# A change to a kernel

A Trainium2 kernel in raw Bass. Each change is traced through the code before it is run; then its result is given, and at the end why.

## The inputs

From the reference program:

~~~python
D_MODEL = 1024
BATCH = 1
SEQ = 256
DEPTH = 2
N_A_LAYERS = DEPTH // 2
N_B_LAYERS = DEPTH - N_A_LAYERS
MLSTM_HEADS = 4
MLSTM_INNER = 2 * D_MODEL
MLSTM_HEAD_DIM = MLSTM_INNER // MLSTM_HEADS
CONV_WIDTH = 4
MLSTM_CHUNK = 128
ATTN_HEADS = 16
ATTN_HEAD_DIM = D_MODEL // ATTN_HEADS
MOBA_BLOCK = 256
MOBA_TOPK = 3
MOBA_QCHUNK = 32
N_EXPERTS = 16
N_GROUPS = 4
EXPERTS_PER_GROUP = N_EXPERTS // N_GROUPS
MOE_TOPK = 2
D_FF_EXPERT = 512
MOE_ROW_BLOCK = 256
DEEPNORM_ALPHA = (2.0 * DEPTH) ** 0.25
DEEPNORM_BETA = (8.0 * DEPTH) ** -0.25
LN_EPS = 1e-5
N_MOD_PER_LAYER = 6
D_FF = 2816
FFN_RESID = 0.5
EPS = 1e-6
GM_WIDTH = 512
GM_GROUPS = 4
GM_GROUP_DIM = GM_WIDTH // GM_GROUPS
GM_CHUNK = 128
MLA_HEADS = 8
MLA_Q_RANK = 384
MLA_KV_RANK = 256
MLA_NOPE = 64
MLA_ROPE = 32
MLA_QK_DIM = MLA_NOPE + MLA_ROPE
MLA_V = 64
MLA_WIDTH = MLA_HEADS * MLA_V
ROPE_THETA = 10000.0
Q_BLOCK = 128
SSD_HEADS = 8
SSD_HEAD_DIM = 64
SSD_INNER = SSD_HEADS * SSD_HEAD_DIM
SSD_GROUPS = 2
def setup_inputs(seed=0):
    out = dict(first_inputs(seed))
    for name, value in second_inputs(seed + 1).items():
        if name != "x":
            out[name + "_2"] = value
    return out
def setup_inputs(seed=0):
    import zlib
    import numpy as np
    out = dict(_drawn_inputs(seed))
    spreads = {}
    factors = {'a_gn_g': 8.0,
     'a_skip': 8.0,
     'gm_v_norm_2': 7.39,
     'mla_q_norm_2': 8.0,
     'mla_kv_norm_2': 5.56,
     'mla_q_gain_2': 8.0,
     'mla_k_gain_2': 8.0,
     'ssd_conv_b_2': 3.019}
    for name, (base, spread) in spreads.items():
        noise = np.random.default_rng([zlib.crc32(name.encode()), seed]).standard_normal(out[name].shape)
        drawn = base * np.exp(spread * noise) if base else spread * noise
        out[name] = __import__('jax').numpy.asarray(drawn.astype(out[name].dtype))
    for name, factor in factors.items():
        out[name] = (out[name] * factor).astype(out[name].dtype)
    return out
~~~

## The kernel

This version passes the check below. Parts that the changes do not touch are left out, as marked.

~~~python
from contextlib import ExitStack
import numpy as np
import concourse.bass as bass
from concourse import mybir
F32 = mybir.dt.float32
F32R = mybir.dt.float32r
I32 = mybir.dt.int32
ALU = mybir.AluOpType
ACT = mybir.ActivationFunctionType
AX = mybir.AxisListType
P = 128
T = 256
TT = T // P
D = 1024
DC = D // P
# ... lines 16 to 27 left out
AH = 16
AD = D // AH
NE = 16
NGRP = 4
# ... lines 32 to 44 left out
SH = 8
# ... lines 46 to 55 left out
WSLOTS = 4
WCOLS = DC * (512 + SH)
ADA_FIRST = 4
ADA_UNITS = (DEPTH * 6 + 2) * D // 512
ADA_MID = 3 * D * 2 // 512
# ... lines 61 to 63 left out
ADA_NORM = {"ln00": [ADA_UNITS - 2, ADA_UNITS - 1, ADA_MID + 4, ADA_MID + 5],
# ... lines 65 to 69 left out
PAIR_UNITS = 6
# ... lines 71 to 89 left out
class Signal:
    def __init__(self, sem):
        self.sem, self.seen = sem, {}
    def upto(self, who, n=1):
        self.seen[who] = self.seen.get(who, 0) + n
        return self.seen[who]
def build(nc, A, out):
    ctx = ExitStack()
    with ctx:
        def sb(name, shape, dt=F32):
            return ctx.enter_context(nc.sbuf_tensor(name, shape, dt))
        def sem(name):
# ... lines 102 to 111 stand in the diff
            pass
        x_hi = sb("x_hi", [P, DC, T])
        with nc.sbuf_tensor("ada_parts", [P, DC * T], F32) as ada_parts:
            pass
        x_lo = sb("x_lo", [P, DC, T])
        with nc.sbuf_tensor("SQ", [P, DC, T], F32) as SQ:
            pass
        sq_lo = sb("sq_lo", [P, DC, T])
# ... lines 120 to 125 left out
        with nc.sbuf_tensor("S_pair", [P, TT, T], F32) as S_pair:
            pass
        neg_st = sb("neg_st", [P, TT, T])
        gap("behind_s", LINES - 64)
        neg_qk = sb("neg_qk", [P, TT, T])
        alibi = sb("alibi", [P, TT, T])
        slot_no = sb("slot_no", [P, SLOTS])
# ... lines 133 to 139 stand in the diff
        gainb = sb("gainb", [P, 2, DEPTH, QK])
        wr = sb("wr", [P, DC, NE])
        wif = H[:, 0:4, :].rearrange("p k t -> p (k t)").rearrange("p (k n) -> p k n", k=DIC)
        bif = sb("bif", [NH, 2])
        brb = sb("brb", [P, NE])
        dtb = sb("dtb", [P, DEPTH, SH])
        alb = sb("alb", [P, DEPTH, SH])
        dsk = sb("dsk", [P, DEPTH, SI // P])
        posi = sb("posi", [P, TT], I32)
# ... lines 149 to 156 stand in the diff
        nrm = sb("nrm", [P, 2, T])
        sm = sb("sm", [P, 540])
        cT = sb("cT", [P, DC])
        with nc.sbuf_tensor("arena", [P, 18904], F32) as arena:
            pass
        with ExitStack() as overlay:
            def part(name, shape):
                return overlay.enter_context(nc.sbuf_tensor(name, shape, F32))
            part("before_y", [P, 5232])
            y_hi, y_lo = (part(name, [P, 4, T]) for name in ("y_hi", "y_lo"))
            part("before_w", [P, 8320 - 7280])
            wt_merge = [part(name, [P, WBUFS, DC * P]) for name in ("wm_hi", "wm_lo")]
        with ExitStack() as overlay:
            part("before_slots", [P, 5728])
            slots4 = part("slots4", [P, TT, 4, SLOTS])[:, :, :, :]
        with ExitStack() as overlay:
            wt_mix = [part(name, [P, 2, DC * P]) for name in ("wx_hi", "wx_lo")]
# ... lines 174 to 179 stand in the diff
        gap("behind_w_lo", LINES - 16)
        h_split = sb("h_split", [P, DC, 2, T])
# ... lines 182 to 188 left out
        def ysum(m):
            return yacc[m // 2][:, (m % 2) * T:(m % 2 + 1) * T]
        def view(off, *shape, parts=P):
            n = int(np.prod(shape))
            v = arena[0:parts, off:off + n]
            if len(shape) == 2:
                return v.rearrange("p (a b) -> p a b", a=shape[0])
            if len(shape) == 3:
                return v.rearrange("p (a b c) -> p a b c", a=shape[0], b=shape[1])
            return v
# ... lines 199 to 213 left out
        w_landed = [sem(f"w_landed{i}") for i in range(WSLOTS)]
# ... lines 215 to 229 left out
        h_ready = Signal(sem("h_ready"))
        h2_ready = Signal(sem("h2_ready"))
# ... lines 232 to 268 left out
        w_hi_ready, w_lo_ready = ([sem(f"{name}_{part}_ready") for name in ("gate", "up", "down")]
# ... lines 270 to 272 left out
        y1_summed = sem("y1_summed")
        sum_done = sem("sum_done")
        part_scattered = sem("part_scattered")
        normed = Signal(sem("normed"))
# ... lines 277 to 286 left out
        flagged = sem("flagged")
        scattered = sem("scattered")
# ... lines 289 to 294 stand in the diff
        prob_ready = Signal(sem("prob_ready"))
        rope_in = Signal(sem("rope_in"))
# ... lines 297 to 320 left out
        def bank_of(name):
            return bank[uses[name] % 4]
        def full(name):
            k = uses[name]
            return bank_full[k % 4], k // 4 + 1
# ... lines 326 to 331 left out
        def moe_slot(l, n):
# ... lines 333 to 337 left out
            return (wring[:, (moe_first[l][0] + j - MOE_AHEAD) % WSLOTS, 0:size],)
# ... lines 339 to 342 left out
            j = n % MOE_SLOTS
            return moe_landed[j], 16 * len(moe_slot(l, n)) * (l * len(range(j, PAIRS * PAIR_UNITS, MOE_SLOTS)) + n // MOE_SLOTS + 1)
# ... lines 345 to 350 stand in the diff
            if k == 2:
                o = m * 2 * cols
                return wring[:, tags.index(tag) % WSLOTS, o:o + 2 * cols].rearrange("p (k n) -> p k n", k=2)
            return wring[:, tags.index(tag) % WSLOTS, 0:k * cols].rearrange("p (k n) -> p k n", k=k)[:, :, m * P:(m + 1) * P]
        def part_tile(lo, phase, q):
            k, cols = split[phase][1][q][2:4]
            n = cols if k == 2 else P
            w = (wt_w_in if phase == "w_in" else wt_mix if "mix" in phase else wt_merge)[lo]
# ... lines 359 to 408 left out
        gbc = view(8192, NE, T)
        gT = view(12288, T, parts=NE)
        sg_o, sgw_o, hid_o = (view(12544 + 256 * i, T) for i in range(3))
        gate_t, mask_t, number_t, gate_o = (
            sm[:, a:a + TT * NE].rearrange("p (n m) -> p n m", n=TT) for a in (0, 304, 336, 200))
# ... lines 414 to 420 stand in the diff
        yA, yB, yC = (view(1024 * i, 4, T) for i in range(3))
        zs = view(10368, 4, T)
# ... lines 423 to 456 left out
        def _(pe):
            mm = nc.tensor.matmul
            def fill(name):
                k = len(uses)
                uses[name] = k
                if k >= 4:
                    pe.wait_ge(bank_drained[k % 4], k // 4)
                return bank[k % 4]
            def filled(name, ins):
                ins.then_inc(bank_full[uses[name] % 4], 1)
            def weights(tag, wait=True):
                u = len(tags)
                tags.append(tag)
                freed.append(None)
                if wait:
                    pe.wait_ge(w_landed[u % WSLOTS], 48 * (u // WSLOTS + 1))
                return wring[:, u % WSLOTS, :]
            def used_by(name):
                freed[-1] = full(name)
            def product(name, w, rhs, fresh=None, part=P):
                b = fill(name)
                n = w.shape[1]
                for k in range(n):
                    if fresh is not None:
                        pe.wait_ge(fresh.sem, fresh.upto("pe"))
                    last = mm(b[0:part, 0:T], w[:, k, :], rhs[:, k, :], start=(k == 0), stop=(k == n - 1))
                filled(name, last)
            def part_product(phase, q, hi, lo, fresh=False):
# ... lines 485 to 487 left out
                for i, (w, x) in enumerate(((0, hi), (1, hi), (0, lo))):
# ... lines 489 to 491 left out
                    for k in range(n):
                        if fresh and i != 1:
                            ready = x_lo_ready if i else x_hi_ready
# ... lines 495 to 498 left out
            def out_product(l, q, hf, m):
# ... lines 500 to 502 left out
                w_hi, w_lo = (part_tile(lo, phase, q) for lo in range(2))
                for a in range(2):
# ... lines 505 to 508 left out
                    for i in range(TT):
                        for n, (x, w) in enumerate(((x_hi, w_hi), (x_hi, w_lo), (x_lo, w_hi))):
                            last = mm(yacc[2 * hf + i][:, :], x[:, k, i * P:(i + 1) * P].bitcast(F32R),
                                      w[:, a, :].bitcast(F32R), start=(k == n == 0), stop=(k == DC - 1 and n == 2),
                                      skip_group_check=True)
# ... lines 514 to 540 left out
            def ada_unit(n):
# ... lines 542 to 550 left out
                for k in range(DC):
                    g = 32 * (k % 4)
                    last = mm(b[g:g + 32, :], cT[:, k:k + 1].broadcast_to([P, 32]), w[:, k, :], start=(k < 4), stop=(k >= DC - 4),
                              skip_group_check=True)
# ... lines 555 to 685 left out
            def layer_norm(tag):
                units = ADA_NORM.get(tag, [])
                if tag == "ln01":
                    ada_unit(units[0])
                column_sums(f"{tag}.mean", X, DC, sum_ready)
                if tag == "ln00":
                    ada_unit(units[0])
                elif tag == "ln01":
                    ada_turn(units[0])
                    ada_unit(units[1])
                column_sums(f"{tag}.var", SQ, DC, squared)
                if tag == "ln00":
                    ada_unit(units[1])
                    ada_turn(units[0])
                elif tag == "ln01":
                    ada_unit(units[2])
                    ada_turn(units[1])
                elif tag == "ln10":
                    ada_unit(units[0])
# ... lines 705 to 729 left out
            def swiglu(tag):
# ... lines 731 to 733 left out
                def up(i, j, fresh=False):
                    for g in range(2):
# ... lines 736 to 740 left out
                        def whole(c, start, stop):
                            return mm(b[:, :], r(w_hi[:, j % 2, g, c * HB:(c + 1) * HB]),
                                      r(h_split[:, c, :, :].rearrange("p a t -> p (a t)")), start=start, stop=stop,
                                      skip_group_check=True)
# ... lines 745 to 841 left out
            def moe(l):
                def gather(q):
                    def tile(k, n, part):
                        b = bank_of(f"moe{l}.xg{q}.{k // 2}")
                        for i in range(TT):
                            last = mm(b[:, (k % 2) * T:(k % 2 + 1) * T], part[:, i, k, :].bitcast(F32R),
                                      slots4[:, i, :, :].rearrange("p e s -> p (e s)").bitcast(F32R),
                                      start=(k % 2 == n == i == 0), stop=(k % 2 == n == 1 and i == TT - 1),
                                      skip_group_check=True)
# ... lines 851 to 886 left out
                def unit(p, n, k):
# ... lines 888 to 899 left out
                def scatter(p):
                    for step in ("S", "d0", "d1"):
                        pe.wait_ge(*drained(f"moe{l}.{step}{p}"))
                    for m in range(DC):
                        if p == PAIRS - 1 and m and m % 2 == 0:
                            last.then_inc(part_scattered, 1)
                        for n, part in enumerate((ye_hi, ye_lo)):
                            last = mm(ysum(m), part[:, m * P:(m + 1) * P].bitcast(F32R), S_e[p % 2].bitcast(F32R),
                                      start=(p == n == 0 and m % 2 == 0), stop=(p == PAIRS - 1 and n == 1 and m % 2 == 1),
                                      skip_group_check=True)
# ... lines 910 to 943 left out
            def general(l, last_uses):
# ... lines 945 to 957 left out
                with pe.Fori(0, NE * (FE // HB)) as i:
# ... lines 959 to 965 left out
                    for m in range(DC):
                        last = mm(ysum(m), wring[:, 2, m * P:(m + 1) * P], hid_o, start=False, stop=False,
                                  skip_group_check=True)
                    last.then_inc(over_down[l], 1)
            def attention(tag, heads, q_of, k_of, v_of, before=None, after=None):
                def scores(h):
                    if before:
                        before(h)
                    b = fill(f"{tag}.s{h}")
                    mm(b[:, 0:P], q_of(h)[:, 0:P], k_of(h)[:, 0:P], start=True, stop=True)
                    filled(f"{tag}.s{h}", mm(b[:, T:2 * T], q_of(h)[:, P:T], k_of(h), start=True, stop=True))
                def turn(h):
                    pe.wait_ge(prob_ready.sem, prob_ready.upto("pe"))
                    b = fill(f"{tag}.p{h}")
                    E = Es[h % 3]
                    nc.tensor.transpose(b[:, 0:P], E[:, 0, 0:P], ident[:, :])
                    nc.tensor.transpose(b[:, P:T], E[:, 1, 0:P], ident[:, :])
                    filled(f"{tag}.p{h}", nc.tensor.transpose(b[:, T + P:2 * T], E[:, 1, P:T], ident[:, :]))
                def values(h):
                    pe.wait_ge(*drained(f"{tag}.p{h}"))
                    b = fill(f"{tag}.o{h}") if h % 2 == 0 else bank_of(f"{tag}.o{h - 1}")
                    r = 64 * (h % 2)
                    mm(b[r:r + 64, 0:T], v_of(h, 0), PTs[h % 2][:, 0, :], start=True, stop=False)
                    last = mm(b[r:r + 64, P:T], v_of(h, 1), PTs[h % 2][:, 1, P:T], start=False, stop=True)
                    if h % 2:
                        filled(f"{tag}.o{h - 1}", last)
                for it in range(heads + 3):
                    if it < heads:
                        scores(it)
                    if 2 <= it < heads + 2:
                        turn(it - 2)
                    if it >= 3:
                        values(it - 3)
                    if after:
# ... lines 1000 to 1014 stand in the diff
                    ada_turn(ADA_NORM["ln01"][2 + n])
                unit = {}
                for n in range(2):
                    for name in ("bk", "bq", "bo"):
# ... lines 1019 to 1041 stand in the diff
                        freed[unit[f"bo{c // 4}"]] = y1_summed, (DC // 2) * (c + 1)
                def before(h):
                    if h % 2 == 0:
                        pe.wait_ge(*drained(f"bk{h // 2}"))
                        pe.wait_ge(*drained(f"bq{h // 2}"))
                def after(it):
                    if it == 2:
                        for n in range(2):
                            for i in range(TT):
                                pe.wait_ge(*drained(f"bv{n}.{i}"))
                    if it % 2 == 0 and it // 2 + 1 < DC:
                        project(it // 2 + 1)
                    if it % 2 and it >= 5:
                        out_sum((it - 5) // 2)
# ... lines 1056 to 1069 left out
            for l in range(DEPTH):
# ... lines 1071 to 1076 left out
                def unit(tag, k, n):
# ... lines 1078 to 1084 left out
                weights(f"{t}cq", wait=False)
# ... lines 1086 to 1094 left out
                weights(f"{t}xbc0", wait=False)
# ... lines 1096 to 1227 left out
        def _(act):
            f = nc.scalar.activation
            def evac(name, dst, src=None, func=ACT.Copy, last=True, **kw):
                act.wait_ge(*full(name))
                ins = f(dst, bank_of(name)[0:dst.shape[0], 0:T] if src is None else src, func, **kw)
                if last:
                    ins.then_inc(drain_sem(name), 1)
# ... lines 1235 to 1246 left out
            def ada(n):
                evac(f"ada{n}", adar[n % 2], bank_of(f"ada{n}")[:, :])
# ... lines 1249 to 1290 left out
            for h in range(NH):
# ... lines 1292 to 1316 left out
                f(W[:, 1, P:T], W[:, 1, P:T], ACT.Exp, bias=ucol[:, NH + h:NH + h + 1]).then_inc(wexp_ready.sem, 1)
# ... lines 1318 to 1320 left out
            def squares(fresh, moved=None):
                for k in range(DC):
                    if moved is None:
                        act.wait_ge(fresh.sem, fresh.upto("act"))
                    else:
                        act.wait_ge(*drained(f"{moved}{k}"))
                    f(SQ[:, k, :], X[:, k, :], ACT.Square).then_inc(squared.sem, 1)
            def ada_turned(a, i):
# ... lines 1329 to 1334 stand in the diff
                    ada(units[0])
                squares(centered)
                if tag == "ln00":
                    ada(units[0])
                elif tag == "ln01":
# ... lines 1340 to 1345 stand in the diff
                        offset = lnv[:, 2 * n + 1, k:k + 1] if dst is not X else vec("ln_b", (2 * DEPTH - 1) * DC + k)
                        if dst is X:
                            f(h_split[:, k, 0, :].bitcast(F32R), X[:, k, :], ACT.Identity, scale=vec("ffn1", k),
                              bias=lnv[:, 0, k:k + 1]).then_inc(h_hi_ready.sem, 1)
                        f(dst[:, k, :], dst[:, k, :], ACT.Identity, bias=offset).then_inc(ready.sem, 1)
# ... lines 1351 to 1359 stand in the diff
                if phase % 3 == 1:
                    f(x_std[:, 0:1], eps_rms[:, :], ACT.Sqrt)
# ... lines 1362 to 1367 left out
                f(x_std, x_ss, ACT.Sqrt, scale=1.0 / D, bias=eps_rms[:, :]).then_inc(std_ready.sem, 1)
            def scale_rows():
                act.wait_ge(rows_scaled.sem, rows_scaled.upto("act"))
                f(row_scale, yacc[0][:, 0:T], ACT.Copy).then_inc(rbc_ready.sem, 1)
            def routing(l):
                act.wait_ge(*drained(f"logT{l}"))
                f(sm[:, 32:64], sm[:, 32:64], ACT.Exp).then_inc(router_exp.sem, 1)
                for n in range(2 * TT):
                    half, i = divmod(n, TT)
                    act.wait_ge(tok_turned, 2 * TT * l + n + 1)
                    f(tok_hi[:, i, :, half * (P // 2):(half + 1) * (P // 2)].bitcast(F32R),
                      yacc[n][:, :].rearrange("p (c k) -> p k c", k=DC), ACT.Copy).then_inc(tok_split, 1)
# ... lines 1380 to 1390 left out
            def moe(l):
# ... lines 1392 to 1396 left out
                for p in range(PAIRS):
# ... lines 1398 to 1404 left out
                    for n in range(2):
                        name = f"moe{l}.d{n}{p}"
                        act.wait_ge(*full(name))
                        f(ye_hi[:, n * 512:(n + 1) * 512].bitcast(F32R), bank_of(name)[:, :], ACT.Copy).then_inc(ye_ready, 1)
                with act.If(flag > 0):
                    act.wait_ge(over_filled[l], 1)
                    f(gT, bank[0][0:NE, 0:T], ACT.Copy).then_inc(over_moved[l], 1)
# ... lines 1412 to 1419 left out
            def swiglu(tag, n, gain, l, phase, ahead=False):
                k0, d0, u0 = uses[f"{tag}.0"], n * STEPS, tags.index(f"{tag}.0")
                def high(i, j, part):
                    u = u0 + j
                    act.wait_ge(w_landed[u % WSLOTS], i * 48 + 48 * (u // WSLOTS + 1))
                    f(w_hi[:, j % 2, part, :].bitcast(F32R), wring[:, u % WSLOTS, part * DC * HB:(part + 1) * DC * HB],
                      ACT.Copy).then_inc(w_hi_ready[part], 1)
                def step(i, j, ahead=2):
                    first = isinstance(i, int) and i == j == 0
                    for g in range(2):
# ... lines 1430 to 1433 left out
                        f(right[:, g, :], bank[k % 4][:, T:2 * T], ACT.Copy).then_inc(right_ready, 1)
# ... lines 1435 to 1452 left out
                for kk in range(0 if tag == "f10" else DC // 2):
                    act.wait_ge(*full(f"{tag}.x{kk}"))
# ... lines 1455 to 1468 left out
            def attention(tag, heads, o, after=None):
                def exps(h):
                    act.wait_ge(score_ready.sem, score_ready.upto("act"))
                    S, E, c = Ss[h % 2], Es[h % 3], 64 + 8 * (h % 2)
                    f(E[:, 0, 0:P], S[:, 0, 0:P], ACT.Exp, bias=sm[:, c:c + 1], accum_out=sm[:, c + 2:c + 3])
                    f(E[:, 1, :], S[:, 1, :], ACT.Exp, bias=sm[:, c + 1:c + 2], accum_out=sm[:, c + 3:c + 4]) \
                        .then_inc(prob_exp.sem, 1)
                def turned(h):
                    name = f"{tag}.p{h}"
                    evac(name, PTs[h % 2][:, 0, :], last=False)
                    evac(name, PTs[h % 2][:, 1, P:T], bank_of(name)[:, T + P:2 * T])
                for it in range(heads + 3):
                    if it < heads:
                        exps(it)
# ... lines 1483 to 1489 stand in the diff
            routing(0)
            moe(0)
            act.wait_ge(rope_in.sem, rope_in.upto("act"))
# ... lines 1493 to 1512 stand in the diff
            swiglu("f10", 0, "ffn1", 0, 0, True)
            layer_norm("ln11", [(X, x_ready)])
            act.wait_ge(xt_turned, 4)
            act.wait_ge(h_lo_ready.sem, h_lo_ready.upto("act", DC))
            for n in range(4):
                hf, i = divmod(n, 2)
                f(Xt[:, i, hf * 512:(hf + 1) * 512], yacc[n][:, :], ACT.Copy).then_inc(xt_moved, 1)
            for l in range(DEPTH):
# ... lines 1521 to 1525 left out
                for k in range(DC):
# ... lines 1527 to 1530 left out
                    f(x_hi[:, k, :].bitcast(F32R), H[:, k, :], ACT.Copy).then_inc(x_hi_ready.sem, 1)
# ... lines 1532 to 1556 left out
                for n, src in enumerate((Qt, Kt)):
# ... lines 1558 to 1569 left out
                    f(qksq, src.rearrange("p i h d -> p (i h d)"), ACT.Square).then_inc(qkss_ready.sem, 1)
# ... lines 1571 to 1600 left out
                def decay_terms(h):
                    for i, n in ((0, P), (1, T)):
                        last = f(Mh[h % 2][:, i, 0:n], upper[:, i, 0:n], ACT.Identity, scale=da[:, i, h:h + 1],
                                 bias=minus_da[:, i, h:h + 1])
# ... lines 1605 to 1651 left out
        def _(dve):
            v = nc.vector
            tt, ts, stt = v.tensor_tensor, v.tensor_scalar, v.scalar_tensor_tensor
# ... lines 1655 to 1659 left out
            def moved(name, ins):
                ins.then_inc(drain_sem(name), 1)
# ... lines 1662 to 1670 left out
            def ada(n):
                dve.wait_ge(*full(f"adaT{n}"))
                src = bank_of(f"adaT{n}")[:, :].rearrange("p (m g c) -> p m g c", m=4, g=4)[:, :, :, 0]
                moved(f"adaT{n}", v.tensor_reduce(mods[:, 4 * n:4 * n + 4], src, AX.X, ALU.add))
# ... lines 1675 to 1800 left out
            for h in range(NH):
# ... lines 1802 to 1808 left out
                for i in range(TT):
                    dve.wait_ge(*full(f"v{h}.{i}"))
# ... lines 1811 to 1815 left out
                dve.wait_ge(*full(f"mbc{h}"))
# ... lines 1817 to 1820 left out
                dve.wait_ge(*full(f"mS{h}"))
# ... lines 1822 to 1830 left out
            def layer_norm(tag, layer, s, outs=(), between=None):
# ... lines 1832 to 1845 left out
                for m in range(DC):
                    if s == 0 and layer == 0:
                        dve.wait_ge(y0_summed, (NH - 1) * (DC // 2) + m // 2 + 1)
                    elif s == 0:
                        dve.wait_ge(y1_summed, (DC - 1) * (DC // 2) + m // 2 + 1)
# ... lines 1851 to 1856 left out
                dve.wait_ge(*full(f"{tag}.mean"))
                moved(f"{tag}.mean", ts(nrm[:, 1, :], bank_of(f"{tag}.mean")[:, 0:T], -1.0 / D, None, ALU.mult))
                dve.wait_ge(*drained(f"{tag}.mean"))
                for m in range(DC):
                    tt(X[:, m, :], X[:, m, :], nrm[:, 1, :], ALU.add).then_inc(centered.sem, 1)
# ... lines 1862 to 1864 left out
                link(v.reciprocal(nrm[:, 0, :], nrm[:, 0, :]))
                if not outs:
                    for m in range(DC):
                        stt(X[:, m, :], X[:, m, :], g[:, m:m + 1], nrm[:, 0, :], ALU.mult, ALU.mult).then_inc(normed.sem, 1)
# ... lines 1869 to 1878 stand in the diff
                        last = stt(X[:, m, :], X[:, m, :], lnv[:, 4, m:m + 1], nrm[:, 0, :], ALU.mult, ALU.mult)
                    link(last)
                    for m in range(DC):
                        last = ts(X[:, m, :], X[:, m, :], lnv[:, 5, m:m + 1], None, ALU.add)
# ... lines 1883 to 1889 left out
            def tokens_low(l, n):
# ... lines 1891 to 1893 left out
                tt(tok_lo[:, i, :, half_row].bitcast(F32R), yacc[n][:, :].rearrange("p (c k) -> p k c", k=DC),
                   tok_hi[:, i, :, half_row], ALU.subtract).then_inc(tok_lowered, 1)
            def routing(l):
# ... lines 1897 to 1900 left out
                dve.wait_ge(*full(f"logits{l}"))
                moved(f"logits{l}", v.tensor_copy(nrm[0:NE, 1, :], bank_of(f"logits{l}")[0:NE, 0:T]))
                dve.wait_ge(*full(f"logT{l}"))
# ... lines 1904 to 2006 left out
            def swiglu(tag, n, gain, l, ahead):
                k0, d0, u0 = uses[f"{tag}.0"], n * STEPS, tags.index(f"{tag}.0")
                def low(i, j, part):
                    dve.wait_ge(w_hi_ready[part], i * BODY + (d0 + j + 1))
                    tt(w_lo[:, j % 2, part, :].bitcast(F32R),
                       wring[:, (u0 + j) % WSLOTS, part * DC * HB:(part + 1) * DC * HB], w_hi[:, j % 2, part, :],
                       ALU.subtract).then_inc(w_lo_ready[part], 1)
                def step(i, j, ahead=2):
# ... lines 2015 to 2045 left out
                if tag == "f10":
                    for k in range(DC):
                        dve.wait_ge(h_hi_ready.sem, h_hi_ready.upto("dve"))
                        dve.wait_ge(x_ready.sem, x_ready.upto("dve"))
                        stt(h_split[:, k, 1, :].bitcast(F32R), X[:, k, :], vec(gain, l * DC + k), h_split[:, k, 0, :],
                            ALU.mult, ALU.subtract).then_inc(h_lo_ready.sem, 1)
# ... lines 2052 to 2061 left out
                for j in range(2 if tag == "f10" else early, 2):
                    for part in range(2):
                        low(0, j, part)
                low(0, 0, 2)
                turns, rest = swiglu_turns(STEPS)
                for j in range(BODY):
                    step(0, j)
                with dve.Fori(1, turns) as i:
                    for j in range(BODY):
# ... lines 2071 to 2077 stand in the diff
                def scores(h):
                    name, c, S = f"{tag}.s{h}", 64 + 8 * (h % 2), Ss[h % 2]
                    dve.wait_ge(*full(name))
                    b = bank_of(name)
                    score(h, S[:, 0, 0:P], b[:, 0:P], 0, P)
                    moved(name, score(h, S[:, 1, :], b[:, T:2 * T], 1, T))
                    dve.wait_ge(*drained(name))
                    link(v.tensor_reduce(sm[:, c + 4:c + 6], S, AX.X, ALU.max))
                    ts(sm[:, c:c + 2], sm[:, c + 4:c + 6], -1.0, None, ALU.mult).then_inc(score_ready.sem, 1)
                def normed(h):
                    c, E = 64 + 8 * (h % 2), Es[h % 3]
                    dve.wait_ge(prob_exp.sem, prob_exp.upto("dve"))
# ... lines 2090 to 2100 stand in the diff
                c2 = float(np.float32(np.round((two_pi - c1) * 2.0 ** 22) / 2.0 ** 22))
                c3 = float(np.float32(two_pi - c1 - c2))
                magic = 1.5 * 2.0 ** 23
# ... lines 2104 to 2130 left out
                residual()
                norm_ada("ln00")
                rotary_angles()
# ... lines 2134 to 2141 stand in the diff
            def later():
                residual()
                norm_ada("ln10")
# ... lines 2145 to 2148 left out
            def half_step(n):
# ... lines 2150 to 2152 left out
                for y in range(4):
# ... lines 2154 to 2159 left out
                    stt(x, yacc[y][:, :], 0.5, x, ALU.mult, ALU.add).then_inc(xt_ready, 1)
            layer_norm("ln11", 1, 1, between=lambda: ffn_weights(0))
            for l in range(DEPTH):
# ... lines 2163 to 2165 left out
                for k in range(DC):
                    kk, a = divmod(k, 2)
                    name = f"mx{l}.x{kk}"
                    dve.wait_ge(*full(name))
# ... lines 2170 to 2186 left out
                for name, src, n, gain, r in (("cq", cq, 3, "qn", 0), ("ckv", ckv, 2, "kvn", 1)):
                    dve.wait_ge(*drained(f"{t}{name}ms"))
# ... lines 2189 to 2196 left out
                dve.wait_ge(*full(f"{t}dt"))
# ... lines 2198 to 2332 left out
        def _(sp):
# ... lines 2334 to 2339 left out
            def load(tag, *pieces):
# ... lines 2341 to 2345 left out
                for n, (src, k) in enumerate(pieces):
                    cols = src.shape[1]
# ... lines 2348 to 2351 left out
            def ada(n):
                load(f"ada{n}", (A["w_ada"][:, n * 512:(n + 1) * 512], DC))
            def swiglu(tag, sources):
                u0, d0 = nxt[0], freed[nxt[0]][1] - 1
                assert tags[u0] == f"{tag}.0"
                def step(i, j):
# ... lines 2358 to 2376 left out
            def moe(l, units):
# ... lines 2378 to 2380 left out
                for p in range(PAIRS):
# ... lines 2382 to 2384 left out
                    for m in range(PAIR_UNITS):
# ... lines 2386 to 2394 left out
                        src, e = mats[n % PAIR_UNITS // 2], 2 * (n // PAIR_UNITS) + n % 2
# ... lines 2396 to 2421 left out
            def ffn(w_in, w_out):
                def sources(i, j):
                    def cols(o):
# ... lines 2425 to 2475 left out
            for n in range(2):
                cols = slice(n * 512, (n + 1) * 512)
# ... lines 2478 to 2512 left out
        def _(pool):
# ... lines 2514 to 2540 left out
            g.affine_select(out=neg_st[:, :, :], in_=neg_st[:, :, :], compare_op=ALU.is_ge, fill=NEG, **c_less_r)
            g.affine_select(out=neg_qk[:, :, :], in_=neg_qk[:, :, :], compare_op=ALU.is_ge, fill=NEG, **r_less_c)
# ... lines 2543 to 2548 stand in the diff
                for q in range(len(tiles)):
                    pool.wait_ge(wt_hi_ready, first + q + 1)
                    g.tensor_tensor(part_tile(1, f"mix{l}", q).bitcast(F32R), raw_tile(f"mix{l}", q),
                                    part_tile(0, f"mix{l}", q), ALU.subtract).then_inc(wt_lo_ready, 1)
# ... lines 2553 to 2573 left out
~~~

## The check

Each version is built for the chip and then run in the instruction-level simulator with its race detector on. The run must end, and the outputs must be finite and agree with the reference within bounds. A version can fail by a data race, a semaphore race, a deadlock, NaN or inf, wrong values, a read of memory that it has not written, or a refusal by the build. The simulator fills memory that was never written with NaN and refuses most reads of bytes that still belong to an earlier tile. The race detector takes semaphore waits and drains, with what follows from them, as order. Queue order serves between TensorE's matmuls and transposes, except in the row-tile case below; on another engine it does not order a compute instruction's write after an earlier compute instruction's read, whatever the distance. It also counts as data races, when nothing orders them, two engines on one PSUM bank and 32-partition quadrant, reads included; two matmuls from different row tiles of one tiling mode into one bank and quadrant; and two Pool instructions in which different Q7 cores both read or both write the same 16 partitions, the cores being counted from each operand's start partition. A wait on an engine's compute instruction covers its earlier compute instructions. Most reads of SBUF or PSUM bytes last written under another tensor's name are refused, padding included.

## Change 1, to the kernel above

~~~diff
--- before.py
+++ after.py
@@ -102,10 +102,14 @@
             return ctx.enter_context(nc.semaphore(name))
         def gap(name, n):
             sb(name, [P, n])
+        with nc.sbuf_tensor("wring_lo", [P, WSLOTS, WCOLS], F32) as wring_lo:
+            pass
         wring = sb("wring", [P, WSLOTS, WCOLS])
         with nc.sbuf_tensor("Xt", [P, TT, D], F32) as Xt:
             pass
         X = sb("X", [P, DC, T])
+        with nc.sbuf_tensor("hq_lo", [P, DC, T], F32) as hq_lo:
+            pass
         H = sb("H", [P, DC, T])
         gap("before_x_hi", 80)
         with nc.sbuf_tensor("H2", [P, DC, T], F32) as H2:
@@ -133,7 +137,11 @@
         over_flag = sb("over_flag", [1, DEPTH], I32)
         mods = sb("mods", [P, 112])
         lnv = sb("lnv", [P, 6, DC])
+        rank4 = sb("rank4", [P, NGRP])
+        rank16 = sb("rank16", [P, NE])
         with nc.sbuf_tensor("expert_half", [P, D * FE // P // 2], F32) as expert_half:
+            pass
+        with nc.sbuf_tensor("bvo_hi", [P, 2, D], F32) as bvo_hi:
             pass
         gmw = sb("gmw", [P, DEPTH, GMG, P])
         bsb = sb("bsb", [P, DEPTH, GMG, P])
@@ -149,8 +157,6 @@
         posf = sb("posf", [P, TT])
         invf = sb("invf", [P, HR])
         trig = sb("trig", [P, 2, TT, HR])
-        rank4 = sb("rank4", [P, NGRP])
-        rank16 = sb("rank16", [P, NE])
         eps_ln = sb("eps_ln", [P, 1])
         eps_rms = sb("eps_rms", [P, 1])
         one_c = sb("one_c", [P, 1])
@@ -174,6 +180,13 @@
         with ExitStack() as overlay:
             part("before_w_in", [P, 12416])
             wt_w_in = [part(name, [P, WBUFS, DC * P]) for name in ("wi_hi", "wi_lo")]
+        with ExitStack() as overlay:
+            part("before_oa", [P, 6160])
+            oa_hi = part("oa_hi", [P, DC, T])
+            part("before_hq", [P, 8304 - 8208])
+            hq_hi = part("hq_hi", [P, DC, T])
+            part("before_bkq", [P, 10624 - 10352])
+            bkq_hi = part("bkq_hi", [P, 4, DC * P])
         w_hi = sb("w_hi", [P, 2, 3, DC * HB])
         gap("before_w_lo", 16)
         w_lo = sb("w_lo", [P, 2, 3, DC * HB])
@@ -289,6 +302,9 @@
         over_landed, over_filled, over_moved, over_up, over_silu, over_scaled, over_hid, over_down = (
             [sem(f"over_{what}{l}") for l in range(DEPTH)]
             for what in ("landed", "filled", "moved", "up", "silu", "scaled", "hid", "down"))
+        bw_hi_ready, bw_lo_ready, bv_used = sem("bw_hi_ready"), sem("bw_lo_ready"), sem("bv_used")
+        hk_lo_ready, hq_lo_ready = Signal(sem("hk_lo_ready")), Signal(sem("hq_lo_ready"))
+        oa_hi_ready = Signal(sem("oa_hi_ready"))
         down_done = Signal(sem("down_done"))
         score_ready = Signal(sem("score_ready"))
         prob_exp = Signal(sem("prob_exp"))
@@ -345,6 +361,30 @@
         def moe_unit_used(l, n):
             p, m = divmod(n, PAIR_UNITS)
             return full(f"moe{l}.{('g', 'u', 'd1')[m // 2]}{p}")
+        bw_tiles = [("bv", k) for k in range(2 * DC)]
+        for m in range(3):
+            bw_tiles += [("bk", m), ("bq", m)]
+        for c, ms in enumerate(((3,), (4, 5), (6,), (7,))):
+            bw_tiles += [("bo", c)]
+            for m in ms:
+                bw_tiles += [("bk", m), ("bq", m)]
+        bw_tiles += [("bo", c) for c in range(4, DC)]
+        def bw_count(name, i):
+            return bw_tiles.index((name, i)) + 1
+        def bw_raw(ring, name, i):
+            n, c = divmod(i, DC if name == "bv" else 4)
+            w = ring[:, tags.index(f"{name}{n}") % WSLOTS, :]
+            if name == "bv":
+                return w[:, c * 512:(c + 1) * 512]
+            if name == "bo":
+                return w[:, c * D:(c + 1) * D]
+            return w[:, 0:DC * 512].rearrange("p (k n) -> p k n", k=DC)[:, :, c * P:(c + 1) * P]
+        def bw_hi(name, i):
+            if name == "bv":
+                return bvo_hi[:, i // 2 % 2, i % 2 * 512:(i % 2 + 1) * 512]
+            if name == "bo":
+                return bvo_hi[:, i % 2, :]
+            return bkq_hi[:, 2 * (i % 2) + (name == "bq"), :].rearrange("p (k n) -> p k n", k=DC)
         split = {}
         def raw_tile(phase, q):
             _, tag, k, cols, m = split[phase][1][q]
@@ -414,7 +454,8 @@
         qa = view(0, DC, T)
         ka = view(2048, DC, T)
         va = view(4096, TT, D)
-        oa = view(6144, DC, T)
+        hk_hi, hk_lo, oa_lo = sq_lo, x_hi, x_lo
+        AHEAD_O = 4
         Es = [view(15320 + 512 * i, TT, T) for i in range(3)]
         Ss = [view(16856 + 512 * i, TT, T) for i in range(2)]
         PTs = [view(17880 + 512 * i, TT, T) for i in range(2)]
@@ -1000,15 +1041,25 @@
                         after(it)
             def moba():
                 for n in range(2):
-                    w = weights(f"bv{n}")[:, 0:DC * 512].rearrange("p (k n) -> p k n", k=DC)
-                    for i in range(TT):
-                        b = fill(f"bv{n}.{i}")
-                        for k in range(DC):
-                            if n == i == 0:
-                                pe.wait_ge(h2_ready.sem, h2_ready.upto("pe"))
-                            last = mm(b[:, :], H2[:, k, i * P:(i + 1) * P], w[:, k, :],
-                                      start=(k == 0), stop=(k == DC - 1))
-                        filled(f"bv{n}.{i}", last)
+                    weights(f"bv{n}", wait=False)
+                    b = [fill(f"bv{n}.{i}") for i in range(TT)]
+                    for k in range(DC):
+                        w_hi, w_lo = bw_hi("bv", DC * n + k), bw_raw(wring_lo, "bv", DC * n + k)
+                        pe.wait_ge(bw_hi_ready, bw_count("bv", DC * n + k))
+                        if n == 0:
+                            pe.wait_ge(h2_ready.sem, h2_ready.upto("pe"))
+                        for step, (x, w) in enumerate(((hk_hi, w_hi), (hk_hi, w_lo), (hk_lo, w_hi))):
+                            if step == 1:
+                                pe.wait_ge(bw_lo_ready, bw_count("bv", DC * n + k))
+                            if step == 2 and n == 0:
+                                pe.wait_ge(hk_lo_ready.sem, hk_lo_ready.upto("pe"))
+                            for i in range(TT):
+                                last = mm(b[i][:, :], x[:, k, i * P:(i + 1) * P].bitcast(F32R), w.bitcast(F32R),
+                                          start=(k == step == 0), stop=(k == DC - 1 and step == 2), skip_group_check=True)
+                                if k == DC - 1 and step == 2:
+                                    filled(f"bv{n}.{i}", last)
+                        if k < DC - 1:
+                            last.then_inc(bv_used, 1)
                     used_by(f"bv{n}.{TT - 1}")
                     if n == 0:
                         ada_unit(ADA_NORM["ln01"][3])
@@ -1019,23 +1070,34 @@
                         unit[f"{name}{n}"] = len(tags)
                         tags.append(f"{name}{n}")
                         freed.append(None)
-                def landed(tag, k, cols):
-                    u = unit[tag]
-                    pe.wait_ge(w_landed[u % WSLOTS], 48 * (u // WSLOTS + 1))
-                    return wring[:, u % WSLOTS, 0:k * cols].rearrange("p (k n) -> p k n", k=k)
                 def project(m):
                     n, c = divmod(m, 4)
-                    for name, src, fresh in (("bk", H2, None), ("bq", H, h_ready if m == 0 else None)):
-                        w = landed(f"{name}{n}", DC, 512)
-                        product(f"{name}{m}", w[:, :, c * P:(c + 1) * P], src, fresh)
+                    for name, hi, lo in (("bk", hk_hi, hk_lo), ("bq", hq_hi, hq_lo)):
+                        b = fill(f"{name}{m}")
+                        w_hi, w_lo = bw_hi(name, m), bw_raw(wring_lo, name, m)
+                        pe.wait_ge(bw_hi_ready, bw_count(name, m))
+                        for step, (w, x) in enumerate(((w_hi, hi), (w_hi, lo), (w_lo, hi))):
+                            if step == 2:
+                                pe.wait_ge(bw_lo_ready, bw_count(name, m))
+                            for k in range(DC):
+                                if m == 0 and name == "bq" and step < 2:
+                                    ready = (h_ready, hq_lo_ready)[step]
+                                    pe.wait_ge(ready.sem, ready.upto("pe"))
+                                last = mm(b[:, 0:T], w[:, k, :].bitcast(F32R), x[:, k, :].bitcast(F32R),
+                                          start=(k == step == 0), stop=(k == DC - 1 and step == 2))
+                        filled(f"{name}{m}", last)
                         if c == 3:
                             freed[unit[f"{name}{n}"]] = full(f"{name}{m}")
                 def out_sum(c):
-                    w = landed(f"bo{c // 4}", 4, D)
+                    w_hi, w_lo = bw_hi("bo", c), bw_raw(wring_lo, "bo", c)
+                    pe.wait_ge(bw_lo_ready, bw_count("bo", c))
                     pe.wait_ge(*drained(f"moba.o{2 * c}"))
                     for m in range(DC):
-                        last = mm(ysum(m), w[:, c % 4, m * P:(m + 1) * P], oa[:, c, :], start=(c == 0 and m % 2 == 0),
-                                  stop=(c == DC - 1 and m % 2 == 1), skip_group_check=True)
+                        for step, (w, x) in enumerate(((w_hi, oa_hi[:, c, :]), (w_lo, oa_hi[:, c, :]),
+                                                       (w_hi, oa_lo[:, c % AHEAD_O, :]))):
+                            last = mm(ysum(m), w[:, m * P:(m + 1) * P].bitcast(F32R), x.bitcast(F32R),
+                                      start=(c == step == 0 and m % 2 == 0),
+                                      stop=(c == DC - 1 and step == 2 and m % 2 == 1), skip_group_check=True)
                         if m % 2:
                             last.then_inc(y1_summed, 1)
                     if c % 4 == 3:
@@ -1329,6 +1391,22 @@
                 name = f"adaT{a}"
                 evac(name, ada_raw[i].rearrange("p (m g) -> p m g", m=4),
                      bank_of(name)[:, :].rearrange("p (m g c) -> p m g c", m=4, g=4)[:, :, :, 0])
+            def moba_high(name, i):
+                u = tags.index(f"{name}{i // (DC if name == 'bv' else 4)}")
+                act.wait_ge(w_landed[u % WSLOTS], 48 * (u // WSLOTS + 1))
+                if name == "bv" and i >= 4:
+                    n, k = divmod(i - 4, DC)
+                    if k < DC - 1:
+                        act.wait_ge(bv_used, (DC - 1) * n + k + 1)
+                    else:
+                        act.wait_ge(*full(f"bv{n}.{TT - 1}"))
+                elif name == "bo":
+                    act.wait_ge(*full(f"bv1.{TT - 1}"))
+                    if i >= 2:
+                        act.wait_ge(y1_summed, (DC // 2) * (i - 1))
+                elif name != "bv":
+                    act.wait_ge(*full(f"{name}{i - 2}" if i >= 2 else f"ada{ADA_NORM['ln01'][3]}"))
+                f(bw_hi(name, i).bitcast(F32R), bw_raw(wring, name, i), ACT.Copy).then_inc(bw_hi_ready, 1)
             def layer_norm(tag, outs):
                 units = ADA_NORM.get(tag, [])
                 if tag == "ln01":
@@ -1340,6 +1418,20 @@
                     ada_turned(units[0], 0)
                     ada(units[1])
                 evac(f"{tag}.var", nrm[:, 0, :], func=ACT.Sqrt, scale=1.0 / D, bias=eps_ln[:, :])
+                if tag == "ln01":
+                    for k in range(4):
+                        moba_high("bv", k)
+                    for n, (src, dst, ready) in enumerate(((H2, hk_hi, h2_ready), (H, hq_hi, h_ready))):
+                        if n:
+                            ada(units[2])
+                            ada_turned(units[1], 1)
+                        for k in range(DC):
+                            act.wait_ge(normed.sem, normed.upto("act"))
+                            f(dst[:, k, :].bitcast(F32R), src[:, k, :], ACT.Identity, bias=lnv[:, 2 * n + 1, k:k + 1]) \
+                                .then_inc(ready.sem, 1)
+                            if k >= 4:
+                                moba_high("bv", 4 * n + k)
+                    return
                 for n, (dst, ready) in enumerate(outs):
                     for k in range(DC):
                         act.wait_ge(normed.sem, normed.upto("act"))
@@ -1351,9 +1443,6 @@
                 if tag == "ln00":
                     ada(units[1])
                     ada_turned(units[0], 0)
-                elif tag == "ln01":
-                    ada(units[2])
-                    ada_turned(units[1], 1)
                 elif tag == "ln10":
                     ada(units[0])
             def token_scale(phase):
@@ -1483,7 +1572,13 @@
                     if 2 <= it < heads + 2:
                         turned(it - 2)
                     if it >= 4 and it % 2 == 0:
-                        evac(f"{tag}.o{it - 4}", o[:, (it - 4) // 2, :])
+                        if o is not None:
+                            evac(f"{tag}.o{it - 4}", o[:, (it - 4) // 2, :])
+                        else:
+                            name = f"{tag}.o{it - 4}"
+                            act.wait_ge(*full(name))
+                            f(oa_hi[:, (it - 4) // 2, :].bitcast(F32R), bank_of(name)[:, 0:T], ACT.Copy) \
+                                .then_inc(oa_hi_ready.sem, 1)
                     if after:
                         after(it)
             layer_norm("ln00", [(H, h_ready)])
@@ -1493,20 +1588,33 @@
             for a in range(2):
                 last = f(trig[:, a, :, :], trig[:, a, :, :], ACT.Sin)
             last.then_inc(rope_ready.sem, 1)
-            layer_norm("ln01", [(H2, h2_ready), (H, h_ready)])
+            layer_norm("ln01", [])
             for n in range(2):
                 for i in range(TT):
                     evac(f"bv{n}.{i}", va[:, i, n * 512:(n + 1) * 512], bank_of(f"bv{n}.{i}")[:, :])
                 if n == 0:
                     ada(ADA_NORM["ln01"][3])
                 ada_turned(ADA_NORM["ln01"][2 + n], 2 + n)
+                if n == 0:
+                    for name, ks in (("bv", range(DC + 4, 2 * DC)), ("bk", range(1)), ("bq", range(1)), ("bk", range(1, 2)),
+                                     ("bq", range(1, 2))):
+                        for k in ks:
+                            moba_high(name, k)
             def projected(it):
                 m = it // 2 + 1
                 if it % 2 == 0 and m < DC:
                     evac(f"bk{m}", ka[:, m, :])
                     evac(f"bq{m}", qa[:, m, :], scale=AD ** -0.5)
+                    if it >= 0 and m + 1 < DC:
+                        moba_high("bk", m + 1)
+                        if it != 4:
+                            moba_high("bq", m + 1)
+                if it == 5:
+                    moba_high("bq", 4)
+                elif it % 2:
+                    moba_high("bo", (it - 1) // 2 if it < 5 else (it - 3) // 2)
             projected(-2)
-            attention("moba", AH, oa, projected)
+            attention("moba", AH, None, projected)
             layer_norm("ln10", [(H, h_ready)])
             routing(1)
             moe(1)
@@ -1869,10 +1977,17 @@
                     normed.upto("dve", DC)
                     return
                 for n, (dst, _, _, ready) in enumerate(outs):
-                    for m in range(DC):
-                        stt(dst[:, m, :], X[:, m, :], lnv[:, 2 * n, m:m + 1], nrm[:, 0, :], ALU.mult, ALU.mult) \
-                            .then_inc(normed.sem, 1)
-                    ready.upto("dve", DC)
+                    for m in range(DC + 1):
+                        if m < DC:
+                            stt(dst[:, m, :], X[:, m, :], lnv[:, 2 * n, m:m + 1], nrm[:, 0, :], ALU.mult, ALU.mult) \
+                                .then_inc(normed.sem, 1)
+                        if tag == "ln01" and m:
+                            hi, lo, lo_ready = ((hk_hi, hk_lo, hk_lo_ready), (hq_hi, hq_lo, hq_lo_ready))[n]
+                            dve.wait_ge(ready.sem, ready.upto("dve"))
+                            stt(lo[:, m - 1, :].bitcast(F32R), dst[:, m - 1, :], lnv[:, 2 * n + 1, m - 1:m], hi[:, m - 1, :],
+                                ALU.add, ALU.subtract).then_inc(lo_ready.sem, 1)
+                    if tag != "ln01":
+                        ready.upto("dve", DC)
                 dve.wait_ge(normed.sem, normed.upto("dve", DC * len(outs)))
                 def residual():
                     for m in range(DC):
@@ -2071,7 +2186,7 @@
                         step(i, j)
                 for j in range(rest):
                     step(turns, j, min(2, rest - 1 - j))
-            def attention(tag, heads, score):
+            def attention(tag, heads, score, after=None):
                 for i in range(2):
                     last = v.memset(Ss[i][:, 0, P:T], NEG)
                 link(last)
@@ -2090,11 +2205,13 @@
                     link(v.reciprocal(sm[:, c + 6:c + 8], sm[:, c + 2:c + 4]))
                     ts(E[:, 0, 0:P], E[:, 0, 0:P], sm[:, c + 6:c + 7], None, ALU.mult)
                     ts(E[:, 1, :], E[:, 1, :], sm[:, c + 7:c + 8], None, ALU.mult).then_inc(prob_ready.sem, 1)
-                for it in range(heads + 1):
+                for it in range(heads + 3 if after else heads + 1):
                     if it < heads:
                         scores(it)
-                    if it >= 1:
+                    if 1 <= it <= heads:
                         normed(it - 1)
+                    if after:
+                        after(it)
             def rotary_angles():
                 two_pi = 2 * np.pi
                 c1 = 6.28125
@@ -2134,8 +2251,16 @@
             moe(0, later)
             kv_shift = DEPTH * 6 * DC
             layer_norm("ln01", 0, 1, [(H2, kv_shift, kv_shift + DC, h2_ready), (H, *modulation(1, 0), h_ready)])()
+            def out_low(it):
+                c, odd = divmod(it - 4, 2)
+                if c >= 0 and not odd:
+                    dve.wait_ge(oa_hi_ready.sem, oa_hi_ready.upto("dve"))
+                    if c >= AHEAD_O:
+                        dve.wait_ge(y1_summed, (DC // 2) * (c - AHEAD_O + 1))
+                    name = f"moba.o{2 * c}"
+                    moved(name, tt(oa_lo[:, c % AHEAD_O, :].bitcast(F32R), bank_of(name)[:, 0:T], oa_hi[:, c, :], ALU.subtract))
             attention("moba", AH, lambda h, dst, b, i, n: stt(dst, alibi[:, i, 0:n], 2.0 ** (-8.0 * (h + 1) / AH), b,
-                                                              ALU.mult, ALU.add))
+                                                              ALU.mult, ALU.add), out_low)
             norm_ada("ln01")
             residual = layer_norm("ln10", 1, 0, [(H, *modulation(1, 1), h_ready)])
             routing(1)
@@ -2543,6 +2668,10 @@
             g.affine_select(out=alibi[:, :, :], in_=alibi[:, :, :], compare_op=ALU.is_ge, fill=NEG, **r_less_c)
             g.iota(slot_no[:, :], pattern=[[1, SLOTS]], base=1, channel_multiplier=0,
                    allow_small_or_imprecise_dtypes=True).then_inc(consts_made, 1)
+            for n, (name, i) in enumerate(bw_tiles):
+                pool.wait_ge(bw_hi_ready, n + 1)
+                g.tensor_tensor(bw_raw(wring_lo, name, i).bitcast(F32R), bw_raw(wring, name, i), bw_hi(name, i),
+                                ALU.subtract).then_inc(bw_lo_ready, 1)
             for l in range(DEPTH):
                 first, tiles = split[f"mix{l}"]
                 pool.wait_ge(down_done.sem, (2 * l + 1) * STEPS - 1)
~~~

### Trace

1. Hunks in order.
 - `wring_lo` is allocated and released, then `wring` takes the same address. `hq_lo` and `H` do the same.
 - `rank4` and `rank16` move ahead of `expert_half`. `bvo_hi` shares the start of `expert_half` and `gmw`.
 - New parts in the arena's bytes: `oa_hi`, `hq_hi`, `bkq_hi`.
 - New semaphores: `bw_hi_ready`, `bw_lo_ready`, `bv_used`, `hk_lo_ready`, `hq_lo_ready`, `oa_hi_ready`.
 - `bw_tiles` and helpers. `hk_hi, hk_lo, oa_lo = sq_lo, x_hi, x_lo`; `oa` is dropped.
 - PE: bv, bk, bq and bo products become three F32R passes.
 - ACT: `moba_high`, a new ln01 path, `oa_hi`, and splits between iterations.
 - DVE: the low parts of both normed tensors, and `out_low`.
 - Pool: 40 subtractions into `wring_lo`.

2. Arena placement. `oa_hi` is 6160 to 8208, `hq_hi` 8304 to 10352, `bkq_hi` 10624 to 14720 floats. `va` ends at 6144, `Es` starts at 15320, and the arena ends at 18904. Live tensors do not meet. `bvo_hi` has 2*1024 = 2048 floats and `expert_half` has 1024*512/128/2 = 2048, so no new footprint. The `gmw` load is left out, but `expert_half`, for layer 1 too, already occupied those bytes. The ranks lie outside it. Persistent space does not grow.

3. Does the tile order agree on three engines? `bw_tiles` gives bv0..15, bk0, bq0, bk1, bq1, bk2, bq2, bo0, bk3, bq3, bo1, bk4, bq4, bk5, bq5, bo2, bk6, bq6, bo3, bk7, bq7, bo4..7: 40. ACT issues bv0..3 before the loop, bv4..7 in the first loop, bv8..11 in the second, then bv12..15, bk0, bq0, bk1, bq1. In attention: it=0 bk2, bq2; it=1 bo0; it=2 bk3, bq3; it=3 bo1; it=4 bk4 only; it=5 bq4; it=6 bk5, bq5; it=7 bo2; it=8 bk6, bq6; it=9 bo3; it=10 bk7, bq7; it=11, 13, 15, 17 bo4..7. The sequences are equal, so each `bw_count` names the right increment. Pool walks the list itself.

4. Aliased normed tensors. `hk_lo` is `x_hi`, on `H2`'s bytes. DVE writes H2[m], ACT waits `normed`, reads it into `hk_hi`, and raises `h2_ready`. DVE waits `dve.wait_ge(ready.sem, ready.upto("dve"))` before overwriting block m-1 in place. ACT's read is over, and DVE's own earlier write is covered through `normed`. For m=8 only the low part runs. The value is (dst + bias) - hi. `hk_hi` lies on `SQ`: ACT first evacuates `ln01.var`, so PE has finished with SQ. `hq_lo` on `H` follows the same lines. PE no longer reads H2 or H under the old names. Counts: 8 each on `h2_ready`, `hk_lo_ready`, `h_ready`, `hq_lo_ready`; `normed` 16, matching `DC * len(outs)`.

5. Can ACT and PE block each other in bv? bv4 on ACT waits `bv_used` 1, after `h2_ready` reached 5. PE's k=0 needs tile 1 high and low and `hk_lo_ready` 1, all supplied. bv7 waits 4. bv8..10 wait 5..7, and bv11 waits full(bv0.1), where k=7 needs tile 8, split already. bv12..15 wait 8..11; PE k=0..3 of n=1 use tiles 9..12, already split. Each count follows the last matmul on the slot's old tile. That matmul came after PE's `bw_lo_ready` wait, so Pool's read of the high tile is covered too.

6. Banks around bv. With ada u2 at use a: adaT u1 a+1, bv0.0 a+2, bv0.1 a+3, ada u3 a+4, adaT u2 a+5, bv1.0 a+6, bv1.1 a+7. bv0.0 needs ada u1 drained and bv0.1 needs the variance drained; ACT does both before its first `moba_high`. ACT's `ada(units[2])` and `ada_turned(units[1], 1)` now fall between the two loops; PE issues both before bv, and adaT u2's bank needs only that. bv1.0 and bv1.1 need the bv0 evacuations, which precede bv12. No cycle.

7. Ring slots. With bv0 at unit b: bv1 b+1, bk0 b+2, bq0 b+3, bo0 b+4, bk1 b+5, bq1 b+6, bo1 b+7. bq1 reuses bk0's slot after full(bk3). Would ACT wait too early for bq4? PE runs project(3) at it=4, and ACT asks for bq4 at it=5, after evacuating bk3 and bq3: that is why it=4 skips it. bk4 at it=4 needs only bv1's slot. bo4 needs bq0's slot, free after full(bq3). Each final PE use has waited for Pool, so a reload cannot overtake ACT's or Pool's read. Pool writes exactly the bytes it read, once per tile. Untouched columns stay `wring`, and PE reads low parts as `wring_lo`. The reload puts the name `wring` back before ordinary readers.

8. Attention cycle. At PE it=4, after o0 (use z), come s4 z+1, p2 z+2, bk3 z+3, bq3 z+4, so bq3's fill waits for o0's drain, now DVE's. DVE it=4 needs s4, prob_exp of head 3, then `oa_hi_ready`. ACT it=4 gives that after exps(4) and turned(2), neither needing bq3. It closes; it=6 has the same shape with s6, p4, bk4, bq4. ACT and DVE read the bank one after the other, ordered by `oa_hi_ready`, so no bank conflict. The sole drain increment is the DVE one, and the next increment on that bank needs PE's refill.

9. bo counts. bo2 at ACT it=7 waits `y1_summed` 4, from out_sum(0) at PE it=5. bo4 at it=11 waits 12, from out_sum(2) at PE it=9. bo7 at it=17 waits 24, from out_sum(5) at it=15. `oa_lo` slot c%4 waits 4*(c-3), which is out_sum(c-4); c=7 waits 16. DVE's loop is 19 long, so c reaches 7. bk and bq slots wait for the product two earlier. bk0 and bq0 wait full of ada u3, behind PE's older arena reads, and `normed` covers DVE's.

10. Does `oa_lo` destroy ada state? `x_lo` shares `ada_parts`, whose users are left out, as is the placement of `adar` and `ada_raw`. `oa_lo` touches only blocks 0..3, the first 1024 floats. No printed line shows a live reader there.

11. Legality and groups. Every F32R operand is written through an F32R output by ACT, DVE or Pool. Pool touches SBUF only, all operands from partition 0, so each core stays in its own 16 partitions. DVE has one PSUM input. `start=(c == step == 0 and m % 2 == 0)` fires once per bank; odd m finds clear bits and overwrites, as the Trainium skill's PSUM page describes for a second group in disjoint columns. bv has one start in each of two banks.

12. Forecast: nothing printed fails. The riskiest access is the in-place low write over H2, closed by DVE's wait on `ready`; next is the o drain moved to DVE, closed by ACT's it=4 order. Remaining doubt lies in left-out users of `ada_parts` and the `gmw` load.

Verdict before the run: it passes the check (chance of passing: 77 in 100).

### Result

The version passed the check. It also gave the right result on a Trainium2 chip.

## Why change 1 passed

A near version deadlocked:

~~~text
DeadlockException: Deadlock detected!
simulate(): machine quiescent with 30 timeline(s) still parked — deadlock:
  core 0 I-12497: parked on SemWait { wait: SyncWait { sync_type: semaphore, id: 114, ant_name: Some("bank_full2"), wait_mode: sem_ge_imm, wait_value: Some(64), wait_reg: None }, receive_overhead_ns: 8 }
  core 0 I-16000: parked on SemWait { wait: SyncWait { sync_type: semaphore, id: 115, ant_name: Some("bank_full3"), wait_mode: sem_ge_imm, wait_value: Some(64), wait_reg: None }, receive_overhead_ns: 7 }
[cut]
~~~

From that version to this one:

~~~diff
--- before.py
+++ after.py
@@ -2206,11 +2206,11 @@
                     ts(E[:, 0, 0:P], E[:, 0, 0:P], sm[:, c + 6:c + 7], None, ALU.mult)
                     ts(E[:, 1, :], E[:, 1, :], sm[:, c + 7:c + 8], None, ALU.mult).then_inc(prob_ready.sem, 1)
-                for it in range(heads + 5 if after else heads + 1):
+                for it in range(heads + 3 if after else heads + 1):
                     if it < heads:
                         scores(it)
+                    if 1 <= it <= heads:
+                        normed(it - 1)
                     if after:
                         after(it)
-                    if 1 <= it <= heads:
-                        normed(it - 1)
             def rotary_angles():
                 two_pi = 2 * np.pi
@@ -2253,5 +2253,5 @@
             layer_norm("ln01", 0, 1, [(H2, kv_shift, kv_shift + DC, h2_ready), (H, *modulation(1, 0), h_ready)])()
             def out_low(it):
-                c, odd = divmod(it - 5, 2)
+                c, odd = divmod(it - 4, 2)
                 if c >= 0 and not odd:
                     dve.wait_ge(oa_hi_ready.sem, oa_hi_ready.upto("dve"))
~~~

The easiest place to break was the drain of the `moba.o` banks, which moved from ACT to DVE. Take `moba.o0` as use z. PE then fills s4 (z+1), p2 (z+2), bk3 (z+3) and bq3 (z+4). So bq3's `fill` at `it` 4 waits for `o0` to drain. `c, odd = divmod(it - 4, 2)` gives that drain in DVE's own `it` 4. There DVE needs only s4, head 3's `prob_exp` and `oa_hi_ready`, and none of them needs bq3.

The near version had `divmod(it - 5, 2)`. The drain then came in DVE's `it` 5, after `scores(5)`, which waits for s5 (z+5). PE issues s5 only after bq3. So PE waits for DVE's drain and DVE waits for PE's s5. ACT, at `evac(f"bq{m}", ...)` in `it` 4, waits too.

The message fits: bq3 and s5 are consecutive uses in adjacent banks, and both waits ask for 64, on `bank_full2` and `bank_full3`. They are likely ACT's wait on bq3 and DVE's on s5; the text does not name the pair. The range and the place of `normed` changed as well, but `scores` came first in both versions, so neither opens the cycle. The deciding rule is in the code: `fill` waits for the bank's use four earlier.

The trace in hindsight. Step 8 decided it: it found bq3 waiting for `o0`'s drain and DVE supplying that drain in `it` 4.

Step 7 has a false reason: "that is why it=4 skips it". At `it` 4 the evacuations of bk3 and bq3 already stand before the `moba_high` calls, so a bq4 call there would follow them as well. The code printed does not give the reason for the delay to `it` 5.

The recounted tile order, `bv_used` values and `y1_summed` waits agree with the code. Step 10, and step 2's remark on the `gmw` load, rested on left-out lines; the simulator pass settles them for the check, and the chip's right result shows no harm in that run.

To carry over. When a bank's drain moves to another engine, number the fills around it. Check that the drain precedes, in the new engine's program order, any wait on a product that PE issues after the fill needing that bank.
